# A change to a kernel

A Trainium2 kernel in raw Bass. Each change is traced through the code before it is run; then its result is given, and at the end why.

## The inputs

From the reference program:

~~~python
D_MODEL = 1024
BATCH = 1
SEQ = 512
DEPTH = 2
MEM_LEN = 256
RET_HEADS = 4
RET_DK = 64
RET_DV = 128
RET_CHUNK = 256
MOBA_HEADS = 4
MOBA_DH = 64
MOBA_BLOCK = 256
MOBA_TOPK = 3
MOBA_QCHUNK = 32
MEM_HEADS = 4
MEM_DH = 64
N_GROUPS = 4
EXPERTS_PER_GROUP = 4
N_EXPERTS = N_GROUPS * EXPERTS_PER_GROUP
TOPK_IN_GROUP = 2
EXPERT_FF = 512
EPS = 1e-6
PAD_MULT = 256
RET_QK = RET_HEADS * RET_DK
RET_V = RET_HEADS * RET_DV
MOBA_W = MOBA_HEADS * MOBA_DH
MEM_W = MEM_HEADS * MEM_DH
D_MIX = RET_V + MOBA_W + MEM_W
IN_SPLITS = [RET_QK, RET_QK, RET_V, RET_V, MOBA_W, MOBA_W, MOBA_W, MEM_W]
D_IN = sum(IN_SPLITS)
SPLIT_POINTS = [int(v) for v in np.cumsum(IN_SPLITS)[:-1]]
kernel_name = "hymba_retention_moba_memory_hmoe"
_drawn_inputs = setup_inputs
def setup_inputs(seed: int = 0) -> dict:
    key = jax.random.key(seed)
    ks = jax.random.split(key, 24)
    f32 = jnp.float32
    def nrm(k, shape, fan_in):
        return jax.random.normal(k, shape, f32) * (fan_in ** -0.5)
    def gain(k, shape):
        return 1.0 + 0.02 * jax.random.normal(k, shape, f32)
    return {
        "x": jax.random.normal(ks[0], (BATCH, SEQ, D_MODEL), f32),
        "mem": jax.random.normal(ks[1], (BATCH, MEM_LEN, D_MODEL), f32),
        "norm1_g": gain(ks[2], (DEPTH, D_MODEL)),
        "w_in": nrm(ks[3], (DEPTH, D_MODEL, D_IN), D_MODEL),
        "ret_norm_g": gain(ks[4], (DEPTH, RET_HEADS, RET_DV)),
        "moba_qn_g": gain(ks[5], (DEPTH, MOBA_DH)),
        "moba_kn_g": gain(ks[6], (DEPTH, MOBA_DH)),
        "mem_norm_g": gain(ks[7], (DEPTH, D_MODEL)),
        "w_mem_kv": nrm(ks[8], (DEPTH, D_MODEL, 2 * MEM_W), D_MODEL),
        "mem_qn_g": gain(ks[9], (DEPTH, MEM_DH)),
        "mem_kn_g": gain(ks[10], (DEPTH, MEM_DH)),
        "w_out": nrm(ks[11], (DEPTH, D_MIX, D_MODEL), D_MIX),
        "norm2_g": gain(ks[12], (DEPTH, D_MODEL)),
        "w_router_grp": nrm(ks[13], (DEPTH, D_MODEL, N_GROUPS), D_MODEL),
        "b_router_grp": 0.01 * jax.random.normal(ks[14], (DEPTH, N_GROUPS), f32),
        "w_router_exp": nrm(ks[15], (DEPTH, D_MODEL, N_EXPERTS), D_MODEL),
        "b_router_exp": 0.01 * jax.random.normal(ks[16], (DEPTH, N_EXPERTS), f32),
        "w_exp_gate": nrm(ks[17], (DEPTH, N_EXPERTS, D_MODEL, EXPERT_FF), D_MODEL),
        "w_exp_up": nrm(ks[18], (DEPTH, N_EXPERTS, D_MODEL, EXPERT_FF), D_MODEL),
        "w_exp_down": nrm(ks[19], (DEPTH, N_EXPERTS, EXPERT_FF, D_MODEL), EXPERT_FF),
    }
def setup_inputs(seed=0):
    import zlib
    import numpy as np
    out = dict(_drawn_inputs(seed))
    spreads = {}
    factors = {'moba_qn_g': 4.79,
     'moba_kn_g': 4.806,
     'mem_norm_g': 5.296,
     'mem_qn_g': 7.809,
     'mem_kn_g': 8.0,
     'b_router_exp': 3.018,
     'ret_norm_g': 2.91}
    for name, (base, spread) in spreads.items():
        noise = np.random.default_rng([zlib.crc32(name.encode()), seed]).standard_normal(out[name].shape)
        drawn = base * np.exp(spread * noise) if base else spread * noise
        out[name] = __import__('jax').numpy.asarray(drawn.astype(out[name].dtype))
    for name, factor in factors.items():
        out[name] = (out[name] * factor).astype(out[name].dtype)
    return out
~~~

## The kernel

This version passes the check below. Parts that the changes do not touch are left out, as marked.

~~~python
import concourse.bass as bass
from concourse import mybir
from contextlib import ExitStack
DEPTH, SEQ, D, MEM = 2, 512, 1024, 256
D_IN, E_N, FF = 2560, 16, 512
NT = SEQ // 128
KT = D // 128
FT = FF // 128
H, DH = 4, 64
CH = 512
NS, NW = 8, 4
NX = 6
U_MEM, U_PROJ, U_OUT = 4, 20, 8
# ... lines 14 to 36 left out
def build(nc, a, out):
    f32, f32r, bf16 = mybir.dt.float32, mybir.dt.float32r, mybir.dt.bfloat16
    i32, u32 = mybir.dt.int32, mybir.dt.uint32
    ACT, ALU, AX = mybir.ActivationFunctionType, mybir.AluOpType, mybir.AxisListType
    ctx = ExitStack()
    with ctx:
        def sb(name, shape, dt=f32, scope=ctx):
            return scope.enter_context(nc.sbuf_tensor(name, shape, dt))
        x = sb("x", [128, NT, D])
        stage = sb("stage", [128, NS, D])
        w_hi = sb("w_hi", [128, NW, D], f32r)
        w_lo = sb("w_lo", [128, NW, D], f32r)
        with ExitStack() as part:
            hT_hi = sb("hT_hi", [128, KT, SEQ], f32r, scope=part)
            hT_lo = sb("hT_lo", [128, KT, SEQ], f32r, scope=part)
# ... lines 52 to 56 left out
        gvec = sb("gvec", [128, D])
        con = sb("con", [128, N_CONST])
        g_ret = sb("g_ret", [128, H * 128])
# ... lines 60 to 66 stand in the diff
        rstdq = sb("rstdq", [128, 56])
        ssr = sb("ssr", [128, 16])
        rstdr = sb("rstdr", [128, 16])
# ... lines 70 to 73 left out
        lg = sb("lg", [128, NT, 20])
        gp = sb("gp", [128, NT, 8])
        ep = sb("ep", [128, NT, 8])
        top = sb("top", [128, NT, 8])
        topi = sb("topi", [128, NT, 8], u32)
        gnum = sb("gnum", [128, NT])
        gexp = sb("gexp", [128, NT, 4])
        gw = sb("gw", [128, NT])
        oneg = sb("oneg", [128, NT, 4])
        prod = sb("prod", [128, NT, 16])
        td = sb("td", [128, NT])
        te = sb("te", [128, NT])
        wtok = sb("wtok", [128, 2, NT])
        enum = sb("enum", [128, 2, NT])
        one_e = sb("one_e", [128, 2, NT, 16])
        sel = sb("sel", [128, NT, 16], bf16)
        ones_b = sb("ones_b", [128, 128], bf16)
# ... lines 91 to 96 stand in the diff
        vals = sb("vals", [128, 2, NT, VALS])
        slot_tok = sb("slot_tok", [128, E_N], i32)
        slot_pair = sb("slot_pair", [128, E_N], i32)
# ... lines 100 to 104 left out
        ident = const("ident")
# ... lines 106 to 111 left out
        with ExitStack() as part:
            pq = {c: sb(f"proj{c}", [128, NT, CH], scope=part) for c in (0, 1, 4, 3)}
            pq[2] = pq[3]
            hd = sb("hd", [128, 3, 2, SEQ], scope=part)
            ckT = sb("ckT", [128, 2, MEM], scope=part)
            probs = sb("probs", [128, 2, 512], scope=part)
# ... lines 118 to 123 stand in the diff
        with ExitStack() as part:
            xg = sb("xg", [128, 2, D], scope=part)
            xgT_hi = sb("xgT_hi", [128, 2, KT, 128], f32r, scope=part)
# ... lines 127 to 137 left out
        mem_rows = pq[0][:, :, :].rearrange("p (t a) c -> p t (a c)", t=2)
        g_norm1 = hd[:, 0, :, :].rearrange("p g c -> p (g c)")
# ... lines 140 to 146 stand in the diff
        kd = act[:, 3, 0:512].rearrange("p (t c) -> p t c", t=2)
        qdT = hd[:, 2, :, 0:256]
        state = hd[:, 2, :, 256:512]
        bank = [ctx.enter_context(nc.psum_tensor(f"bank{i}", [128, 512], f32)) for i in range(8)]
        h2_d = nc.dram_tensor("h2_scratch", (SEQ, D), f32).ap()
        y_d = nc.dram_tensor("pair_rows", (2 * SEQ, D), f32).ap()
        def sem(name):
            return ctx.enter_context(nc.semaphore(name))
# ... lines 155 to 160 left out
        s_stage = [sem(f"s_stage{i}") for i in range(NS)]
        s_early = [sem(f"s_early{i}") for i in range(NS)]
        s_hi = sem("s_hi")
        s_lo = sem("s_lo")
        s_used = sem("s_used")
# ... lines 166 to 174 left out
        s_wr = sem("s_wr")
        s_h2st = sem("s_h2st")
        s_xg = [sem(f"s_xg{i}") for i in range(2)]
        s_yst = [sem(f"s_yst{i}") for i in range(2)]
        s_yg = [sem(f"s_yg{i}") for i in range(8)]
        s_first = sem("s_first")
        s_cb = sem("s_cb")
        s_known = sem("s_known")
# ... lines 183 to 190 stand in the diff
        s_tr = sem("s_tr")
        s_trh = sem("s_trh")
        s_trl = sem("s_trl")
# ... lines 194 to 217 left out
        s_ssr = sem("s_ssr")
        s_stdr = sem("s_stdr")
        s_yr = sem("s_yr")
        s_gate = sem("s_gate")
# ... lines 222 to 229 stand in the diff
        s_td = sem("s_td")
        s_te = sem("s_te")
# ... lines 232 to 249 left out
        s_yfree = sem("s_yfree")
# ... lines 251 to 261 left out
        def bc(ap, shape):
            return ap.to_broadcast(shape)
        def apart(eng):
            eng.sem_inc(s_apart, 1)
# ... lines 266 to 275 left out
        def make_hi(eng, at, n):
            base, loads = at
# ... lines 278 to 283 stand in the diff
                src = early_unit(n)
            else:
                beside = NS if aside and n >= EARLY.stop else 0
                eng.wait_ge(s_stage[n % NS], loads + 16 * ((n - beside) // NS + 1))
                src = stage[:, n % NS, :]
            eng.wait_ge(s_used, base + (n + 1 if n < NW else n + 1 + NW - NX))
            eng.activation(x_hi[n % NX], src, ACT.Copy).then_inc(s_hi, 1)
        def expert_lo(eng, base, n, aside=False):
            src = early_unit(n) if aside and n in EARLY else stage[:, n % NS, :]
            eng.wait_ge(s_hi, base + n + 1)
            eng.tensor_tensor(x_lo[n % NX], src, x_hi[n % NX].bitcast(f32), ALU.subtract).then_inc(s_lo, 1)
        def make_lo(eng, base, n):
            eng.wait_ge(s_hi, base + n + 1)
            eng.tensor_tensor(w_lo[:, n % NW, :], stage[:, n % NS, :],
                              w_hi[:, n % NW, :].bitcast(f32), ALU.subtract).then_inc(s_lo, 1)
# ... lines 299 to 304 left out
        def _(sp):
# ... lines 306 to 317 left out
            def load_pass(base0, first):
# ... lines 319 to 333 left out
                    downs(base, e - 1, n + 4, aside)
                    gate_up(base, e, n + 8, 4, aside)
# ... lines 336 to 342 stand in the diff
                for k, (src, split) in enumerate(units):
                    sp.dma_start(early[:, k, :].rearrange("p (k c) -> p k c", k=split), src)\
                        .then_inc(s_early[k], 16)
                def turn(pair, aside):
                    base = sp.snap(base0 + pair * (2 * U_E))
                    for i in range(2):
                        step(base, sp.snap(flat[0] + pair * 2 + (i + 1)), U_FIRST + U_E * i, aside)
# ... lines 350 to 354 left out
            sp.dma_start(con[:, 0:N_FIRST], a["const_pack"][:, 0:N_FIRST]).then_inc(s_first_c, 16)
# ... lines 356 to 388 left out
            for t in range(NT):
                sp.wait_ge(s_x, 16 * DEPTH + 4 * (t + 1))
# ... lines 391 to 393 left out
        def _(pool):
# ... lines 395 to 397 left out
            pool.sem_inc(s_begun, 1)
            pool.memset(gp[:, :, :], NEG).then_inc(s_pad, 1)
# ... lines 400 to 406 stand in the diff
            with pool.Fori(0, DEPTH) as layer:
                chain = Chain(pool, s_pool)
# ... lines 409 to 420 left out
                pool.dma_start(r_bias[:, 0:4], row(a["b_router_grp"])).then_inc(s_small, 16)
                pool.dma_start(r_bias[:, 4:20], row(a["b_router_exp"])).then_inc(s_small, 16)
# ... lines 423 to 428 stand in the diff
                                                            ([SEQ, 0], 0, 0))):
                    pool.iota(vals[:, :, :, c], [[steps[0], 2], [steps[1], NT]], base=base_, channel_multiplier=by_row,
                              allow_small_or_imprecise_dtypes=True).then_inc(s_lit, 1)
                pool.wait_ge(s_hm, 2)
                pool.dma_start(gvec[:, :], row(a["norm2_g"])).then_inc(s_gain[2], 16)
                pool.wait_ge(s_pev, 12)
                pool.wait_ge(s_tr, 12)
# ... lines 436 to 457 left out
                pool.wait_ge(s_h2st, layer * 64 + 64)
# ... lines 459 to 462 left out
                with pool.Fori(0, rounds) as r:
                    p = pool.snap(passes, min_val=0, max_val=NT * DEPTH)
                    def gather(i, col):
                        pool.tensor_copy(tok_now[:, i, :], slot_tok[:, bass.ds(col, 1)]).then_inc(s_last, 1)
                    def gather_dma(i, rows):
                        pool.indirect_dma_start(
# ... lines 469 to 475 stand in the diff
                        apart(pool)
                        pool.indirect_dma_start(
# ... lines 478 to 485 stand in the diff
                    for i in range(2):
                        gather_dma(i, slot_tok[:, i:i + 1])
                    with pool.Fori(0, E_N // 2 - 1) as pair:
                        e2 = pool.snap(pair * 2)
                        for i in range(2):
                            pool.wait_ge(s_xgt, e2 + (i + 1))
                            gather(i, pair * 2 + (i + 2))
                            pool.wait_ge(s_last, e2 + (i + 1))
                            apart(pool)
                            gather_dma(i, tok_now[:, i, :])
                            scatter(i, e2, p * 128 + pair * 16, pair * 2 + i)
# ... lines 497 to 503 stand in the diff
                    pool.sem_inc(s_go, 1)
                    pool.reg_add(passes, passes, 1)
            load_results()
        @block.scalar
        def _(sc):
            sc.wait_ge(s_first_c, 16)
            passes = sc.alloc_register("act_passes")
# ... lines 511 to 516 left out
            with sc.Fori(0, DEPTH) as layer:
# ... lines 518 to 522 left out
                def root(dst, src, n, s):
                    sc.activation(dst, src, ACT.Sqrt, bias=eps, scale=1.0 / n).then_inc(s, 1)
                def bank_hi(j, b, dst):
                    sc.wait_ge(s_tr, j + 1)
                    sc.activation(dst, bank[b][:, :].rearrange("p (k c) -> p k c", k=4), ACT.Copy).then_inc(s_trh, 1)
# ... lines 528 to 537 left out
                for t in range(NT):
                    sc.wait_ge(s_x, layer * 16 + 4 * (t + 1))
                    squares(x[:, t, :], 2 + t)
                    root(rstd[:, 2 + t:3 + t], ss[:, 2 + t:3 + t], D, s_std)
                for k in range(4):
                    make_hi(sc, base, 4 + k)
                    for j in (2 * k, 2 * k + 1):
                        bank_hi(4 + j, (6, 7, 0, 1, 2, 3, 6, 7)[j],
                                hT_hi[:, 4 * (j % 2):4 * (j % 2) + 4, 128 * k:128 * k + 128])
                for t in range(2):
# ... lines 548 to 555 stand in the diff
                            sc.wait_ge(s_proj, 3 * n + t + 1)
                        else:
                            sc.wait_ge(s_used, base[0] + (U_MEM + 4 * n + 4 + NW))
                        sc.activation(pq[CHUNKS[n]][:, t, :], bank[CHUNK_BANK[n] + t][:, :],
                                      ACT.Silu if CHUNKS[n] == 2 else ACT.Copy).then_inc(s_pev, 1)
                for n in range(3):
                    for k in range(4):
                        make_hi(sc, base, 8 + 4 * n + k)
                    if n:
                        sc.wait_ge(s_ssq, n)
                        part_ = slice(0, 32) if n == 1 else slice(32, 56)
                        root(rstdq[:, part_], ssq[:, part_], DH, s_stdq)
                    evacuate(n)
                for j in range(24):
# ... lines 570 to 585 left out
                    if j in FREED_AT:
                        make_hi(sc, base, 20 + FREED_AT[j])
# ... lines 588 to 616 stand in the diff
                rounds = rounds_of(sc)
                with sc.Fori(0, rounds) as r:
                    p2 = sc.snap(passes, min_val=0, max_val=NT * DEPTH)
                    base_p = sc.snap(layer * U_ATT + U_ATT + p2 * U_PASS), ring(), False
                    sc.sem_inc(s_ye, 1)
# ... lines 622 to 661 left out
                    def turn(pair, aside):
                        base_e = sc.snap(base_p[0] + pair * (2 * U_E)), \
                            sc.snap(base_p[1] + (pair * (2 * U_E * per_unit) - passed[0])), aside
                        if aside:
                            for k in range(NS):
                                sc.wait_ge(s_early[k], p2 * 16 + 16)
                            passed[0] = 16
                        for k in range(2):
                            step(held(sc, pair * 2 + (k + 1)), (k + 1) % 2, base_e, U_FIRST + U_E * k)
# ... lines 671 to 682 left out
        def _(dv):
# ... lines 684 to 695 left out
            with dv.Fori(0, DEPTH) as layer:
# ... lines 697 to 700 left out
                def bank_lo(j, b, dst, hi):
                    dv.wait_ge(s_trh, j + 1)
                    dv.tensor_tensor(dst, bank[b][:, :].rearrange("p (k c) -> p k c", k=4), hi.bitcast(f32),
                                     ALU.subtract).then_inc(s_trl, 1)
                def hT_part(h, j):
                    return h[:, 4 * (j % 2):4 * (j % 2) + 4, 128 * (j // 2):128 * (j // 2) + 128]
# ... lines 707 to 727 left out
                with dv.If(layer > 0):
                    before = dv.snap(layer * 16, min_val=16, max_val=16 * DEPTH)
# ... lines 730 to 733 left out
                with dv.Else():
                    chain.n = steps
                    for t in range(NT):
                        dv.wait_ge(s_xin[t], 16)
                        dv.sem_inc(s_x, 4)
                        if t:
                            norm_x(t - 1)
                norm_x(NT - 1)
                for k in range(4):
# ... lines 743 to 751 stand in the diff
                    chain(dv.tensor_reduce(dst, v.rearrange("p (h c) -> p h c", h=heads), axis=AX.X, op=ALU.add))
                def head_norm(v, heads, col, gains):
# ... lines 754 to 757 left out
                    for q, g in enumerate(gains):
                        part_ = v3[:, q * n:(q + 1) * n, :]
                        chain(dv.tensor_tensor(part_, part_, bc(g_head[:, g, :].unsqueeze(1), [128, n, DH]), ALU.mult))
                def heads_out(j, b, dst):
                    dv.wait_ge(s_tq, j + 1)
                    dv.tensor_copy(dst, bank[b][:, :]).then_inc(s_tqe, 1)
# ... lines 764 to 840 left out
                for r in range(8):
# ... lines 842 to 846 left out
                    dv.tensor_tensor(probs[:, r % 2, 256:384], bank[r % 2][:, 256:384], dmask[:, h, 0:128],
                                     ALU.mult).then_inc(s_stm, 1)
                    if r == 2:
                        dv.wait_ge(s_r, 1)
                        for g in range(2):
                            half = slice(64 * g, 64 * g + 64)
                            ins = dv.tensor_copy(state[half, :, 128 * g:128 * g + 128],
                                                 bank[4][half, 0:256].rearrange("p (g c) -> p g c", g=2))
# ... lines 855 to 865 stand in the diff
                    for t in (2 * c, 2 * c + 1):
                        for h in range(H):
                            col = slice(128 * h, 128 * h + 128)
                            ins = dv.scalar_tensor_tensor(
                                out=act[:, t, col], in0=bank[(2, 3, 6, 7)[t]][:, col],
# ... lines 871 to 943 stand in the diff
                                     bc(pos[:, q, :].unsqueeze(2), [128, NT, 128]), ALU.is_equal).then_inc(s, 1)
                def read_slots(table, s, done, n, after):
                    v = table.rearrange("p (e c) -> p e c", c=VALS)
                    dv.tensor_reduce(slot_n[:, 0, :], v[:, :, 0:VALS - 1], axis=AX.X, op=ALU.add).then_inc(s, 1)
                    dv.tensor_reduce(slot_n[:, 1, :], v, axis=AX.X, op=ALU.add).then_inc(s, 1)
# ... lines 949 to 951 left out
                    dv.tensor_scalar(slot_tok[:, :], slot_n[:, 0, :], EMPTY, None, ALU.add).then_inc(done, 1)
                    dv.wait_ge(s, n + 2)
                    dv.tensor_scalar(slot_pair[:, :], slot_n[:, 1, :], EMPTY, None, ALU.add).then_inc(done, 1)
                dv.wait_ge(s_lit, layer * (VALS + 1) + VALS + 1)
                dv.tensor_tensor(marks[:, :, :, :].rearrange("p q t (e c) -> p (q t) e c", c=VALS),
                                 bc(one_e[:, :, :, :].rearrange("p q t e -> p (q t) e").unsqueeze(3),
                                    [128, 2 * NT, E_N, VALS]),
# ... lines 959 to 970 stand in the diff
                dv.wait_ge(s_known, 1)
                dv.sem_inc(s_rounds, 1)
# ... lines 973 to 1020 left out
                    def turn(pair, aside):
                        base_e = dv.snap(base_p + pair * (2 * U_E))
                        for k in range(2):
                            step(held(dv, pair * 2 + (k + 1)), (k + 1) % 2, base_e, U_FIRST + U_E * k, aside=aside)
# ... lines 1025 to 1042 left out
        def _(pe):
# ... lines 1044 to 1047 left out
            def three(dst, l_hi, l_lo, r_hi, r_lo, start, stop):
                pe.matmul(dst, l_hi, r_hi, start=start, stop=False)
                pe.matmul(dst, l_hi, r_lo, start=False, stop=False)
                return pe.matmul(dst, l_lo, r_hi, start=False, stop=stop)
# ... lines 1052 to 1059 left out
            def rows(src_hi, src_lo, base, n, j, banks, done=None, only=None, split=None):
                tiles = range(len(banks)) if only is None else [only]
                for t in tiles:
                    if t == 0:
                        pe.wait_ge(s_lo, base + n + 1 + NS)
                    if split is not None:
                        pe.wait_ge(s_trl, split[t])
                    ins = group(src_hi, src_lo, n, j, t, banks[t])
                    if t == len(banks) - 1:
                        ins.then_inc(s_used, 1)
                    elif j == 3 and done is not None:
                        ins.then_inc(done, 1)
            def turn(src, b, s, cols=4):
                for q in range(cols):
                    ins = pe.transpose(bank[b][:, 128 * q:128 * q + 128], src(q), ident)
                ins.then_inc(s, 1)
            with pe.Fori(0, DEPTH) as layer:
# ... lines 1077 to 1218 left out
                for r in range(9):
                    if r < 8:
# ... lines 1221 to 1267 stand in the diff
                        pe.wait_ge(s, first + q)
                        for t in range(NT):
# ... lines 1270 to 1366 left out
    put("iota", np.tile(np.arange(16), (128, 1)))
# ... lines 1368 to 1388 left out
~~~

## The check

Each version is built for the chip and then run in the instruction-level simulator with its race detector on. The run must end, and the outputs must be finite and agree with the reference within bounds. A version can fail by a data race, a semaphore race, a deadlock, NaN or inf, wrong values, a read of memory that it has not written, or a refusal by the build. The simulator fills memory that was never written with NaN and refuses most reads of bytes that still belong to an earlier tile.

## Change 1, to the kernel above

~~~diff
--- before.py
+++ after.py
@@ -60,7 +60,8 @@
         g_head = sb("g_head", [128, 4, DH])
         r_bias = sb("r_bias", [128, 4 + E_N])
         wr = sb("wr", [128, KT, 20])
-        wr_s = sb("wr_s", [128, KT, 40], f32r)
+        wg = sb("wg", [128, KT, 20])
+        g8 = sb("g8", [KT, 128])
         ss = sb("ss", [128, 16])
         rstd = sb("rstd", [128, 16])
         ssq = sb("ssq", [128, 32 + 16 + 8])
@@ -91,6 +92,7 @@
         below_b = sb("below_b", [128, 128], bf16)
         pos = sb("pos", [128, 2, NT])
         tmpr = sb("tmpr", [128, 4])
+        spare = sb("spare", [16, 2])
         rounds_i = sb("rounds_i", [128, 1], i32)
         marks = sb("marks", [128, 2, NT, E_N * VALS], bf16)
         slots = sb("slots", [128, 128])
@@ -118,6 +120,9 @@
             probsT = sb("probsT", [128, 2, 512], scope=part)
             cv = sb("cv", [128, 2, H * DH], scope=part)
         with ExitStack() as part:
+            wx_hi = sb("wx_hi", [128, 4, D], f32r, scope=part)
+            wx_lo = sb("wx_lo", [128, 4, D], f32r, scope=part)
+        with ExitStack() as part:
             sb("mT_below", [128, NT, CH], scope=part)
             mT_hi = sb("mT_hi", [128, KT, MEM], f32r, scope=part)
             mT_lo = sb("mT_lo", [128, KT, MEM], f32r, scope=part)
@@ -140,7 +145,8 @@
         y_rows = [act[:, q, :] for q in range(4)] + \
             [pq[3][:, 2 * q:2 * q + 2, :].rearrange("p a c -> p (a c)") for q in range(2)] + \
             [hd[:, q, :, :].rearrange("p g c -> p (g c)") for q in (1, 2)]
-        lgT = probsT[0:40, 0, :]
+        xT = [hd[:, 2, :, :].rearrange("p g c -> p (g c)").rearrange("p (k c) -> p k c", k=KT),
+              probsT[:, :, :].rearrange("p a c -> p (a c)").rearrange("p (k c) -> p k c", k=KT)]
         sq = act[:, 2, 0:512]
         sqr = probsT
         rot_a, rot_b = act[:, 0, 0:512], act[:, 1, 0:512]
@@ -183,8 +189,10 @@
         s_dve = sem("s_dve")
         s_act = sem("s_act")
         s_pool = sem("s_pool")
-        s_wrh = sem("s_wrh")
-        s_wrl = sem("s_wrl")
+        s_g8 = sem("s_g8")
+        s_wg = sem("s_wg")
+        s_xt = sem("s_xt")
+        s_xc = sem("s_xc")
         s_std = sem("s_std")
         s_hm = sem("s_hm")
         s_h1 = sem("s_h1")
@@ -222,8 +230,6 @@
         s_wo = sem("s_wo")
         s_xo = sem("s_xo")
         s_h2 = sem("s_h2")
-        s_lgt = sem("s_lgt")
-        s_lgc = sem("s_lgc")
         s_lg = sem("s_lg")
         s_ge = sem("s_ge")
         s_gex = sem("s_gex")
@@ -278,6 +284,16 @@
             eng.wait_ge(s_stage[n % NS], loads + 16 * (n // NS + 1))
             eng.wait_ge(s_used, base + n + 1)
             eng.activation(w_hi[:, n % NW, :], stage[:, n % NS, :], ACT.Copy).then_inc(s_hi, 1)
+        def out_hi(eng, at, k):
+            base, loads = at
+            n = 28 + k
+            eng.wait_ge(s_stage[n % NS], loads + 16 * (n // NS + 1))
+            eng.activation(wx_hi[:, k, :], stage[:, n % NS, :], ACT.Copy).then_inc(s_hi, 1)
+        def out_lo(eng, base, k):
+            n = 28 + k
+            eng.wait_ge(s_hi, base + n + 1)
+            eng.tensor_tensor(wx_lo[:, k, :], stage[:, n % NS, :], wx_hi[:, k, :].bitcast(f32), ALU.subtract)\
+                .then_inc(s_lo, 1)
         def expert_hi(eng, at, n):
             base, loads, aside = at
             if aside and n in EARLY:
@@ -336,7 +352,8 @@
                 gate_up(base0, flat[0], 0, 0)
                 gate_up(base0, flat[0], 4, 4)
                 if first:
-                    sp.wait_ge(s_lg, 1)
+                    sp.wait_ge(s_used, base0 + NW)
+                    apart(sp)
                 e = sp.snap(flat[0] + (2 * TURN_E + 1))
                 units = [(down_unit(e - 1, k), 1) for k in (1, 2, 3)] + \
                     [(gate_up_unit(e, k), 2) for k in (4, 5, 6, 7)] + [(gate_up_unit(e + 1, 0), 2)]
@@ -400,7 +417,11 @@
             pool.memset(ep[:, :, :], NEG).then_inc(s_pad, 1)
             passes = pool.alloc_register("pool_passes")
             pool.reg_mov(passes, 0)
+            pool.dma_start(spare[:, :], a["const_pack"][0:16, 0:2]).then_inc(s_yst[1], 16)
             def load_results():
+                for t in range(2):
+                    pool.wait_ge(s_yst[t], pool.snap(passes, min_val=1, max_val=NT * DEPTH) * 128 + 16 * t)
+                apart(pool)
                 for q in range(2 * NT):
                     r0 = SEQ * (q % 2) + 128 * (q // 2)
                     pool.dma_start(y_rows[q], y_d[r0:r0 + 128, :]).then_inc(s_yg[q], 16)
@@ -423,6 +444,8 @@
                 for lo_c, hi_c, name in ((0, 4, "w_router_grp"), (4, 20, "w_router_exp")):
                     pool.dma_start(wr[:, :, lo_c:hi_c], a[name][bass.ds(layer, 1), :, :]
                                    .rearrange("o (k p) e -> p (o k) e", p=128)).then_inc(s_wr, 16)
+                pool.dma_start(g8[:, :], a["norm2_g"][bass.ds(layer, 1), :].rearrange("o (k p) -> (o k) p", p=128))\
+                    .then_inc(s_wr, 16)
                 pool.iota(slots[:, :], [[1, 128]], base=0, channel_multiplier=0,
                           allow_small_or_imprecise_dtypes=True).then_inc(s_lit, 1)
                 for c, (steps, base_, by_row) in enumerate((([0, 0], 0, 1), ([0, 128], 0, 0), ([0, 0], -int(EMPTY), 0),
@@ -469,7 +492,7 @@
                             out=xg[:, i, :], out_offset=None, in_=h2_d,
                             in_offset=bass.IndirectOffsetOnAxis(ap=rows, axis=0),
                             bounds_check=SEQ - 1, oob_is_err=False).then_inc(s_xg[i], 16)
-                    def scatter(i, e2, pair16, col):
+                    def scatter(i, e2, pair16, col, landed=True):
                         pool.wait_ge(s_ye, e2 + (i + 2))
                         pool.tensor_copy(pair_now[:, i, :], slot_pair[:, bass.ds(col, 1)]).then_inc(s_pair, 1)
                         pool.wait_ge(s_pair, e2 + (i + 1))
@@ -478,8 +501,10 @@
                             out=y_d, out_offset=bass.IndirectOffsetOnAxis(ap=pair_now[:, i, :], axis=0),
                             in_=ysb[:, i, :], in_offset=None,
                             bounds_check=2 * SEQ - 1, oob_is_err=False).then_inc(s_yst[i], 16)
-                        pool.wait_ge(s_yst[i], pair16 + 16)
-                        pool.sem_inc(s_yfree, 1)
+                        if landed:
+                            pool.wait_ge(s_yst[i], pair16 + 16 + 16 * i)
+                            pool.sem_inc(s_yfree, 1)
+                    pool.wait_ge(s_yst[1], p * 128 + 16)
                     pool.sem_inc(s_yfree, 2)
                     pool.wait_ge(s_memx, p * 16 + 16)
                     apart(pool)
@@ -497,7 +522,7 @@
                     scatter(0, E_N - 2, p * 128 + (8 * E_N - 16), E_N - 2)
                     pool.wait_ge(s_xgt, E_N)
                     load_memory()
-                    scatter(1, E_N - 2, p * 128 + (8 * E_N - 16), E_N - 1)
+                    scatter(1, E_N - 2, p * 128 + (8 * E_N - 16), E_N - 1, landed=False)
                     pool.wait_ge(s_arrive, p * 3 + 3)
                     apart(pool)
                     pool.sem_clear(range(s_first.num, s_last.num + 1))
@@ -548,8 +573,6 @@
                     sc.wait_ge(s_used, base[0] + (U_MEM + NW))
                     sc.activation(ck[:, t, 0:256], bank[4 + t][:, 0:256], ACT.Copy)
                     sc.activation(cv[:, t, :], bank[4 + t][:, 256:512], ACT.Copy).then_inc(s_mkve, 1)
-                sc.wait_ge(s_wr, layer * 32 + 32)
-                sc.activation(wr_s[:, :, 0:20], wr[:, :, :], ACT.Copy).then_inc(s_wrh, 1)
                 def evacuate(n):
                     for t in range(NT):
                         if t < NT - 1:
@@ -588,29 +611,44 @@
                     if j == 5:
                         evacuate(3)
                 evacuate(4)
+                def y_hi(t):
+                    for j in (2 * t, 2 * t + 1):
+                        bank_hi(12 + j, (0, 1, 4, 5)[j % 4], hT_hi[:, 4 * (j % 2):4 * (j % 2) + 4, 128 * t:128 * t + 128])
+                def ret_root(c):
+                    sc.wait_ge(s_ssr, 2 * c + 2)
+                    root(rstdr[:, 8 * c:8 * c + 8], ssr[:, 8 * c:8 * c + 8], 128, s_stdr)
                 for t in range(NT):
                     sc.wait_ge(s_ro, H * (t // 2 + 1))
                     if t >= 2:
                         sc.wait_ge(s_ssr, t - 1)
                     sc.activation(sqr[:, t % 2, :], bank[(2, 3, 6, 7)[t]][:, :], ACT.Square).then_inc(s_rsq, 1)
-                    if t % 2:
-                        sc.wait_ge(s_ssr, t + 1)
-                        root(rstdr[:, 4 * t - 4:4 * t + 4], ssr[:, 4 * t - 4:4 * t + 4], 128, s_stdr)
-                for j in range(8):
-                    bank_hi(12 + j, (0, 1, 4, 5)[j % 4],
-                            hT_hi[:, 4 * (j % 2):4 * (j % 2) + 4, 128 * (j // 2):128 * (j // 2) + 128])
+                    if t == 1:
+                        ret_root(0)
+                y_hi(0)
+                ret_root(1)
+                y_hi(1)
                 for k in range(4):
-                    make_hi(sc, base, 28 + k)
+                    out_hi(sc, base, k)
+                y_hi(2)
+                y_hi(3)
+                def x_copy(t, half):
+                    sc.wait_ge(s_xt, 2 * t + half + 1)
+                    if t >= 2:
+                        sc.wait_ge(s_lg, t - 1)
+                    sc.activation(xT[t % 2][:, 4 * half:4 * half + 4, :],
+                                  bank[half][:, :].rearrange("p (k c) -> p k c", k=4), ACT.Copy).then_inc(s_xc, 1)
                 for t in range(NT):
-                    sc.wait_ge(s_xo, 5 + t)
+                    if t == NT - 1:
+                        x_copy(t, 0)
+                    sc.wait_ge(s_xo, 2 * t + 2)
                     squares(x[:, t, :], 6 + t)
                     root(rstd[:, 6 + t:7 + t], ss[:, 6 + t:7 + t], D, s_std)
-                for j in range(8):
-                    bank_hi(20 + j, (2, 3, 6, 7, 0, 1, 4, 5)[j],
-                            hT_hi[:, 4 * (j % 2):4 * (j % 2) + 4, 128 * (j // 2):128 * (j // 2) + 128])
-                sc.wait_ge(s_ge, 1)
+                    if t < NT - 1:
+                        for half in range(2):
+                            x_copy(t, half)
+                sc.wait_ge(s_ge, 2)
                 sc.activation(gexp[:, :, :], gexp[:, :, :], ACT.Exp).then_inc(s_gex, 1)
-                sc.wait_ge(s_td, 1)
+                sc.wait_ge(s_td, 2)
                 sc.activation(te[:, :], td[:, :], ACT.Exp).then_inc(s_te, 1)
                 sc.reg_add(loaded, loaded, U_ATT * per_unit)
                 sc.wait_ge(s_known, 1)
@@ -743,9 +781,6 @@
                     make_lo(dv, base, 4 + k)
                     for j in (2 * k, 2 * k + 1):
                         bank_lo(4 + j, (6, 7, 0, 1, 2, 3, 6, 7)[j], hT_part(hT_lo, j), hT_part(hT_hi, j))
-                dv.wait_ge(s_wrh, 1)
-                dv.tensor_tensor(wr_s[:, :, 20:40], wr[:, :, :], wr_s[:, :, 0:20].bitcast(f32), ALU.subtract)\
-                    .then_inc(s_wrl, 1)
                 def head_squares(src, heads, dst):
                     v = sq[:, 0:heads * DH]
                     chain(dv.tensor_tensor(v, src, src, ALU.mult))
@@ -855,11 +890,12 @@
                         ins.then_inc(s_re, 1)
                 dv.wait_ge(s_rot, 1)
                 dv.wait_ge(s_gate, NT)
-                for c in range(2):
+                def ret_squares(c):
                     for t in (2 * c, 2 * c + 1):
                         dv.wait_ge(s_rsq, t + 1)
                         dv.tensor_reduce(ssr[:, 4 * t:4 * t + 4], sqr[:, t % 2, :].rearrange("p (h c) -> p h c", h=H),
                                          axis=AX.X, op=ALU.add).then_inc(s_ssr, 1)
+                def ret_gate(c):
                     dv.wait_ge(s_stdr, c + 1)
                     part_ = rstdr[:, 8 * c:8 * c + 8]
                     chain(dv.reciprocal(part_, part_))
@@ -871,73 +907,92 @@
                                 scalar=rstdr[:, 4 * t + h:4 * t + h + 1], in1=pq[2][:, t, col],
                                 op0=ALU.mult, op1=ALU.mult)
                         ins.then_inc(s_yr, 1)
-                for j in range(8):
-                    bank_lo(12 + j, (0, 1, 4, 5)[j % 4], hT_part(hT_lo, j), hT_part(hT_hi, j))
+                def y_lo(t):
+                    for j in (2 * t, 2 * t + 1):
+                        bank_lo(12 + j, (0, 1, 4, 5)[j % 4], hT_part(hT_lo, j), hT_part(hT_hi, j))
+                ret_squares(0)
+                ret_gate(0)
+                ret_squares(1)
+                y_lo(0)
+                ret_gate(1)
+                y_lo(1)
+                dv.wait_ge(s_yr, NT)
                 for k in range(4):
-                    make_lo(dv, base, 28 + k)
-                def residual(n, t):
+                    out_lo(dv, base, k)
+                y_lo(2)
+                y_lo(3)
+                def residual(t, n):
                     if t < NT - 1:
-                        dv.wait_ge(s_wo, 3 * n + t + 1)
+                        dv.wait_ge(s_wo, 2 * t + n + 1)
                     else:
                         dv.wait_ge(s_used, base + (U_MEM + U_PROJ + 4 * n + 4 + NW))
                     v = x[:, t, 512 * n:512 * n + 512]
-                    dv.tensor_tensor(v, bank[((2, 3, 6, 7), (0, 1, 4, 5))[n][t]][:, :], v, ALU.add)\
-                        .then_inc(s_xo, 1)
+                    dv.tensor_tensor(v, bank[(2, 6)[t % 2] + n][:, :], v, ALU.add).then_inc(s_xo, 1)
                 def norm2(t):
                     dv.wait_ge(s_std, 6 + t)
                     chain(dv.reciprocal(rstd[:, 6 + t:7 + t], rstd[:, 6 + t:7 + t]))
                     norm(act[:, t, :], x[:, t, :], 6 + t, s_h2, gvec[:, :])
-                for t in range(NT):
-                    residual(0, t)
+                def route(first, last):
+                    ts, n = slice(first, last), last - first
+                    dv.wait_ge(s_lg, last)
+                    for t in range(first, last):
+                        for dst, lo_c, hi_c in ((gp[:, t, 0:4], 0, 4), (lg[:, t, 4:20], 4, 20)):
+                            ins = dv.scalar_tensor_tensor(out=dst, in0=bank[4 + t // 3][:, 20 * t + lo_c:20 * t + hi_c],
+                                                          scalar=rstd[:, 6 + t:7 + t], in1=r_bias[:, lo_c:hi_c],
+                                                          op0=ALU.mult, op1=ALU.add)
+                    chain(ins)
+                    for t in range(first, last):
+                        ins = dv.max(top[:, t, :], gp[:, t, :])
+                    chain(ins)
+                    for t in range(first, last):
+                        ins = dv.max_index(topi[:, t, :], top[:, t, :], gp[:, t, :])
+                    chain(ins)
+                    dv.tensor_tensor(gexp[:, ts, :], gp[:, ts, 0:4], bc(top[:, ts, 0:1], [128, n, 4]), ALU.subtract)\
+                        .then_inc(s_ge, 1)
+                    chain(dv.tensor_copy(gnum[:, ts], topi[:, ts, 0]))
+                    chain(dv.tensor_tensor(oneg[:, ts, :], bc(iota[:, 0:4].unsqueeze(1), [128, n, 4]),
+                                           bc(gnum[:, ts].unsqueeze(2), [128, n, 4]), ALU.is_equal))
+                    p4 = prod[:, ts, :].rearrange("p t (g j) -> p t g j", g=4)
+                    chain(dv.tensor_tensor(p4, lg[:, ts, 4:20].rearrange("p t (g j) -> p t g j", g=4),
+                                           bc(oneg[:, ts, :].unsqueeze(3), [128, n, 4, 4]), ALU.mult))
+                    chain(dv.tensor_reduce(ep[:, ts, 0:4], prod[:, ts, :].rearrange("p t (g j) -> p t j g", g=4),
+                                           axis=AX.X, op=ALU.add))
+                    dv.wait_ge(s_ge, 1 if first == 0 else 2)
+                    for t in range(first, last):
+                        ins = dv.max(top[:, t, :], ep[:, t, :])
+                    chain(ins)
+                    dv.tensor_tensor(td[:, ts], top[:, ts, 1], top[:, ts, 0], ALU.subtract).then_inc(s_td, 1)
+                    for t in range(first, last):
+                        ins = dv.max_index(topi[:, t, :], top[:, t, :], ep[:, t, :])
+                    chain(ins)
+                    for q in range(2):
+                        ins = dv.tensor_copy(enum[:, q, ts], topi[:, ts, q])
+                    chain(ins)
+                    for q in range(2):
+                        ins = dv.scalar_tensor_tensor(out=enum[:, q, ts], in0=gnum[:, ts], scalar=4.0, in1=enum[:, q, ts],
+                                                      op0=ALU.mult, op1=ALU.add)
+                    chain(ins)
+                    for q in range(2):
+                        ins = dv.tensor_tensor(one_e[:, q, ts, :], bc(iota.unsqueeze(1), [128, n, 16]),
+                                               bc(enum[:, q, ts].unsqueeze(2), [128, n, 16]), ALU.is_equal)
+                    chain(ins)
                 dv.wait_ge(s_gain[2], layer * 16 + 16)
-                dv.wait_ge(s_tr, 20)
-                for t in range(NT):
-                    residual(1, t)
-                    if t:
-                        norm2(t - 1)
+                for t in range(NT - 1):
+                    for n in range(2):
+                        residual(t, n)
+                    if t == 1:
+                        dv.wait_ge(s_g8, 1)
+                        dv.tensor_tensor(wg[:, :, :], wr[:, :, :], bc(bank[5][:, 0:KT].unsqueeze(2), [128, KT, 20]),
+                                         ALU.mult).then_inc(s_wg, 1)
+                    norm2(t)
+                residual(NT - 1, 0)
+                route(0, NT - 1)
+                residual(NT - 1, 1)
+                dv.wait_ge(s_xt, 2 * NT)
+                dv.tensor_copy(xT[(NT - 1) % 2][:, 4:8, :], bank[1][:, :].rearrange("p (k c) -> p k c", k=4))\
+                    .then_inc(s_xc, 1)
                 norm2(NT - 1)
-                for j in range(8):
-                    bank_lo(20 + j, (2, 3, 6, 7, 0, 1, 4, 5)[j], hT_part(hT_lo, j), hT_part(hT_hi, j))
-                for half in range(2):
-                    c = slice(256 * half, 256 * half + 256)
-                    dv.wait_ge(s_lgt, half + 1)
-                    dv.tensor_copy(lgT[:, c], bank[2 + half][0:40, c]).then_inc(s_lgc, 1)
-                dv.wait_ge(s_lg, 1)
-                logits = bank[6][:, 0:160].rearrange("p (t c) -> p t c", t=NT)
-                chain(dv.tensor_copy(lg[:, :, :], logits[:, :, 20:40]))
-                chain(dv.tensor_tensor(lg[:, :, :], logits[:, :, 0:20], lg[:, :, :], ALU.add))
-                chain(dv.tensor_tensor(lg[:, :, :], lg[:, :, :], bc(r_bias[:, :].unsqueeze(1), [128, NT, 20]),
-                                       ALU.add))
-                chain(dv.tensor_copy(gp[:, :, 0:4], lg[:, :, 0:4]))
-                for t in range(NT):
-                    ins = dv.max(top[:, t, :], gp[:, t, :])
-                chain(ins)
-                for t in range(NT):
-                    ins = dv.max_index(topi[:, t, :], top[:, t, :], gp[:, t, :])
-                dv.tensor_tensor(gexp[:, :, :], gp[:, :, 0:4], bc(top[:, :, 0:1], [128, NT, 4]), ALU.subtract)\
-                    .then_inc(s_ge, 1)
-                dv.wait_ge(s_ge, 1)
-                chain(dv.tensor_copy(gnum[:, :], topi[:, :, 0]))
-                chain(dv.tensor_tensor(oneg[:, :, :], bc(iota[:, 0:4].unsqueeze(1), [128, NT, 4]),
-                                       bc(gnum[:, :].unsqueeze(2), [128, NT, 4]), ALU.is_equal))
-                p4 = prod[:, :, :].rearrange("p t (g j) -> p t g j", g=4)
-                chain(dv.tensor_tensor(p4, lg[:, :, 4:20].rearrange("p t (g j) -> p t g j", g=4),
-                                       bc(oneg[:, :, :].unsqueeze(3), [128, NT, 4, 4]), ALU.mult))
-                chain(dv.tensor_reduce(ep[:, :, 0:4], prod[:, :, :].rearrange("p t (g j) -> p t j g", g=4),
-                                       axis=AX.X, op=ALU.add))
-                for t in range(NT):
-                    ins = dv.max(top[:, t, :], ep[:, t, :])
-                chain(ins)
-                dv.tensor_tensor(td[:, :], top[:, :, 1], top[:, :, 0], ALU.subtract).then_inc(s_td, 1)
-                for t in range(NT):
-                    ins = dv.max_index(topi[:, t, :], top[:, t, :], ep[:, t, :])
-                chain(ins)
-                for q in range(2):
-                    chain(dv.tensor_copy(enum[:, q, :], topi[:, :, q]))
-                    chain(dv.scalar_tensor_tensor(out=enum[:, q, :], in0=gnum[:, :], scalar=4.0, in1=enum[:, q, :],
-                                                  op0=ALU.mult, op1=ALU.add))
-                    chain(dv.tensor_tensor(one_e[:, q, :, :], bc(iota.unsqueeze(1), [128, NT, 16]),
-                                           bc(enum[:, q, :].unsqueeze(2), [128, NT, 16]), ALU.is_equal))
+                route(NT - 1, NT)
                 dv.tensor_tensor(sel[:, :, :], one_e[:, 0, :, :], one_e[:, 1, :, :], ALU.add).then_inc(s_sel, 1)
                 def mark_slots(q, s):
                     dv.tensor_tensor(at_slot[q], bc(slots[:, :].unsqueeze(1), [128, NT, 128]),
@@ -959,12 +1014,12 @@
                                  bc(vals[:, :, :, :].rearrange("p q t c -> p (q t) c").unsqueeze(2),
                                     [128, 2 * NT, E_N, VALS]), ALU.mult).then_inc(s_at, 1)
                 dv.wait_ge(s_cnt, 1)
-                before = bank[3][:, 0:64].rearrange("p (t c) -> p t c", t=NT)
+                before = bank[5][:, 0:64].rearrange("p (t c) -> p t c", t=NT)
                 for q in range(2):
                     chain(dv.tensor_tensor(prod[:, :, :], before, one_e[:, q, :, :], ALU.mult))
                     chain(dv.tensor_reduce(pos[:, q, :], prod[:, :, :], axis=AX.X, op=ALU.add))
                     mark_slots(q, s_at)
-                chain(dv.tensor_reduce(tmpr[:, 0:1], bank[3][:, 64:80], axis=AX.X, op=ALU.max))
+                chain(dv.tensor_reduce(tmpr[:, 0:1], bank[5][:, 64:80], axis=AX.X, op=ALU.max))
                 chain(dv.tensor_scalar(tmpr[:, 1:4], const("limits"), tmpr[:, 0:1], None, ALU.is_lt))
                 chain(dv.tensor_reduce(tmpr[:, 0:1], tmpr[:, 1:4], axis=AX.X, op=ALU.add))
                 dv.tensor_scalar(rounds_i[:, :], tmpr[:, 0:1], 1.0, None, ALU.add).then_inc(s_known, 1)
@@ -1221,47 +1276,85 @@
                         ret_scores(r)
                     if r >= 1:
                         ret_values(r - 1)
-                for j in range(8):
-                    t = j // 2
+                def turn_y(t):
                     pe.wait_ge(s_yr, t + 1)
-                    if j >= 4:
-                        pe.wait_ge(s_trl, 12 + j - 3)
-                    turn(lambda q: act[:, t, 512 * (j % 2) + 128 * q:512 * (j % 2) + 128 * q + 128],
-                         (0, 1, 4, 5)[j % 4], s_tr)
-                for n in range(2):
-                    for j in range(4):
-                        rows(hT_hi, hT_lo, base, 24 + 4 * n + j, j, ((2, 3, 6, 7), (0, 1, 4, 5))[n], s_wo,
-                             split=(14, 16, 18, 20) if n == j == 0 else None)
-                for j in range(8):
-                    pe.wait_ge(s_h2, j // 2 + 1)
-                    turn(lambda q: act[:, j // 2, 512 * (j % 2) + 128 * q:512 * (j % 2) + 128 * q + 128],
-                         (2, 3, 6, 7, 0, 1, 4, 5)[j], s_tr)
-                pe.wait_ge(s_wrl, 1)
+                    for j in (2 * t, 2 * t + 1):
+                        if j >= 4:
+                            pe.wait_ge(s_trl, 12 + j - 3)
+                        turn(lambda q: act[:, t, 512 * (j % 2) + 128 * q:512 * (j % 2) + 128 * q + 128],
+                             (0, 1, 4, 5)[j % 4], s_tr)
+                def out_units(t, n, units):
+                    for j in units:
+                        u = U_MEM + U_PROJ + 4 * n + j
+                        if t == 0:
+                            pe.wait_ge(s_lo, base + u + 1 + NS)
+                        for kk in range(2):
+                            k = 2 * j + kk
+                            cols = slice(512 * kk, 512 * kk + 512)
+                            hi, lo = (wx_hi[:, j, cols], wx_lo[:, j, cols]) if n else (w_hi[:, j, cols], w_lo[:, j, cols])
+                            ins = three(bank[(2, 6)[t % 2] + n][:, :], hT_hi[:, k, 128 * t:128 * t + 128],
+                                        hT_lo[:, k, 128 * t:128 * t + 128], hi, lo, start=k == 0, stop=k == KT - 1)
+                        if t == NT - 1:
+                            ins.then_inc(s_used, 1)
+                        elif j == 3:
+                            ins.then_inc(s_wo, 1)
+                def turn_x(t, half):
+                    pe.wait_ge(s_xo, 2 * t + half + 1)
+                    if t:
+                        pe.wait_ge(s_xc, 2 * t - 1 + half)
+                    for q in range(4):
+                        ins = pe.transpose(bank[half][:, 128 * q:128 * q + 128],
+                                           x[:, t, 512 * half + 128 * q:512 * half + 128 * q + 128], ident)
+                    ins.then_inc(s_xt, 1)
+                def router(t):
+                    pe.wait_ge(s_xc, 2 * t + 2)
+                    for k in range(KT):
+                        ins = pe.matmul(bank[4 + t // 3][:, 20 * t:20 * t + 20], xT[t % 2][:, k, :], wg[:, k, :],
+                                        start=k == 0, stop=k == KT - 1)
+                    ins.then_inc(s_lg, 1)
+                turn_y(0)
+                turn_y(1)
+                pe.wait_ge(s_trl, 14)
+                out_units(0, 0, range(4))
+                turn_y(2)
+                turn_y(3)
+                out_units(0, 1, range(4))
+                pe.wait_ge(s_trl, 16)
+                out_units(1, 0, range(2))
+                pe.wait_ge(s_trl, 18)
                 for half in range(2):
-                    pe.wait_ge(s_trl, 24 + 4 * half)
-                    c = slice(256 * half, 256 * half + 256)
-                    for k in range(KT):
-                        for part_ in ("all", "hi") if k == 0 else ("hi", "all"):
-                            if part_ == "all":
-                                ins = pe.matmul(bank[2 + half][0:40, c], wr_s[:, k, :], hT_hi[:, k, c],
-                                                start=k == 0, stop=k == KT - 1)
-                            else:
-                                pe.matmul(bank[2 + half][0:20, c], wr_s[:, k, 0:20], hT_lo[:, k, c],
-                                          start=False, stop=False)
-                    ins.then_inc(s_lgt, 1)
-                pe.wait_ge(s_lgc, 2)
-                for t in range(NT):
-                    ins = pe.transpose(bank[6][:, 40 * t:40 * t + 40], lgT[:, 128 * t:128 * t + 128],
-                                       ident[0:40, 0:40])
-                ins.then_inc(s_lg, 1)
+                    turn_x(0, half)
+                out_units(1, 0, range(2, 4))
+                out_units(1, 1, range(4))
+                pe.wait_ge(s_trl, 20)
+                pe.wait_ge(s_wr, layer * 48 + 48)
+                apart(pe)
+                pe.transpose(bank[5][:, 0:KT], g8[:, :], ident[0:KT, 0:KT]).then_inc(s_g8, 1)
+                out_units(2, 0, range(2))
+                for half in range(2):
+                    turn_x(1, half)
+                out_units(2, 0, range(2, 4))
+                pe.wait_ge(s_wg, 1)
+                router(0)
+                out_units(2, 1, range(4))
+                out_units(3, 0, range(2))
+                for half in range(2):
+                    turn_x(2, half)
+                out_units(3, 0, range(2, 4))
+                router(1)
+                router(2)
+                out_units(3, 1, range(4))
+                for half in range(2):
+                    turn_x(3, half)
+                router(3)
                 pe.wait_ge(s_cb, 2)
                 pe.wait_ge(s_sel, 1)
                 for t in range(NT):
                     for j in range(t + 1):
-                        pe.matmul(bank[3][:, 16 * t:16 * t + 16], below_b[:, :] if j == t else ones_b[:, :],
+                        pe.matmul(bank[5][:, 16 * t:16 * t + 16], below_b[:, :] if j == t else ones_b[:, :],
                                   sel[:, j, :], start=j == 0, stop=j == t)
                 for j in range(NT):
-                    ins = pe.matmul(bank[3][:, 64:80], ones_b[:, :], sel[:, j, :], start=j == 0, stop=j == NT - 1)
+                    ins = pe.matmul(bank[5][:, 64:80], ones_b[:, :], sel[:, j, :], start=j == 0, stop=j == NT - 1)
                 ins.then_inc(s_cnt, 1)
                 def slot_table(table, s, first, done):
                     for q in range(2):
~~~

### Trace

1. The hunks in order:
- Buffers: `wr_s` (1280 B) leaves; `wg` (640 B), `g8` (8 x 128, 512 B) and `spare` (8 B) come.
- `wx_hi`/`wx_lo`, 16 KiB each, form an overlay at the projection part's base.
- `lgT` leaves; `xT` sits on `hd[:, 2]` and `probsT`.
- Semaphores: `s_wrh`, `s_wrl`, `s_lgt`, `s_lgc` leave; `s_g8`, `s_wg`, `s_xt`, `s_xc` come.
- `out_hi`/`out_lo` convert units 28..31.
- SP: the early loads wait on `s_used` instead of `s_lg`.
- Pool: a 16-count DMA on `s_yst[1]`, waits in `load_results`, a `g8` load, and a last scatter whose landing is awaited later.
- ACT, DVE and PE: output projection by token tile, router on raw x, routing in two parts, counts in bank 5.

2. Space. The plain buffers change by 640+512+8-1280 = -120 B before padding. The projection part holds 32 KiB of `proj`, 12 of `hd`, 2, 4, 4, 2: 56 KiB. The new part takes 32 KiB of it: `wx_hi` on proj0 and proj1, `wx_lo` on proj4 and proj3. `hd` starts at 32 KiB, so `xT` stays clear of `wx`.

3. Can `out_hi` overwrite a projection still being read? ACT runs it after `y_hi(1)`, which needs `s_tr` 16. PE's `turn_y(1)` gives that, after every `ret_values` and after `s_yr` 2. The Trainium skill's TensorE page says matmuls start and complete in program order, so PE's reads are over. DVE reached `s_yr` 2 after `s_rot` and `s_gate`. For `wx_lo`, the gate `pq[2]` is `pq[3]`, and DVE has `dv.wait_ge(s_yr, NT)` before `out_lo`.

4. Retention order by hand. ACT: squares 0, 1, `ret_root(0)`, squares 2, 3, `y_hi(0)`, `ret_root(1)`, `y_hi(1)`. DVE: squares 0, gate 0 (`s_yr` 2), squares 1, `y_lo(0)`, gate 1 (`s_yr` 4), `y_lo(1)`. `y_hi(0)` needs only `turn_y(0)`, hence `s_yr` 1. Gate 1 needs `s_stdr` 2, which follows `y_hi(0)`. No cycle. PE's `turn_y(2)` and `turn_y(3)` want `s_trl` 13..16, supplied by `y_lo(0)` and `y_lo(1)`.

5. Weight units. Units 24..27 sit in `w_*[:, j]` since 24 % 4 = 0; 28..31 go to `wx_*[:, k]` from stage slots 4..7. The PE wait `base + u + 1 + NS` equals the old `rows` wait for the same unit. `s_used` rises at t = 3 only, in order 24..31, eight times as before. The expert wait for n = 0 means unit 28 is used, by which time slots 0..3 of `w_hi` are done.

6. Output banks: t = 0 in 2, 3; t = 1 in 6, 7; then again. Bank 2 held retention tile 0 and is written after `s_yr` 2. Bank 3 held tile 1, covered by the same wait; banks 6 and 7 held tiles 2 and 3, after `s_yr` 4. `out_units(2, 0)` needs residual (0,0): `turn_x(0, 1)` waited `s_xo` 2. `out_units(3, 0)` needs residual (1,0): `turn_x(1, 1)` waited `s_xo` 4. The split groups meet only transposes in banks 0, 1, so no start clears their bits.

7. The removed `dv.wait_ge(s_tr, 20)` guarded `act` before `norm2`. Does anything replace it? `norm2(0)` follows residual (0,1), waiting `s_wo` 2, and that increment comes from `out_units(0, 1)`, issued after `turn_y(3)`. All `act` transposes are complete.

8. Banks 0 and 1 under `turn_x`. Tile 0 follows `s_trl` 18, covering y pieces 0..5, which include both users of each bank. Tile 1 waits `s_xc` 1, 2; tile 3 waits 5, 6. `s_xc` has two incrementers: ACT seven times, DVE once. DVE's needs `s_xt` 8, later than every wait of 6 or less, and `router(3)` waits for all 8. No wait can be met by the wrong increment.

9. `xT` reuse. `x_copy(2)` waits `s_lg` 1 and `x_copy(3, 0)` waits 2. DVE's half of tile 3 follows `route(0, 3)`, hence `s_lg` 3. First use of `hd[:, 2]` and `probsT` follows all retention matmuls and DVE's `ssr` reductions. The scratch that `squares` writes is in left-out lines.

10. Banks 4 and 5. The last y pieces there are 6 and 7; PE waits `s_trl` 20 before the `g8` transpose. Router tiles 0..2 fill bank 4 columns 0..59 as complete groups; DVE reads after `s_lg` 3, when PE writes no more there. Tile 3 takes bank 5 columns 60..79, after `s_wg`. Counts in bank 5 wait for `s_sel`, after DVE's logit read. The slot tables' banks are not printed.

11. Weights and values. PE waits `s_wr` layer*48+48, three full DMAs. DVE reads `wr` after `s_g8`, so that wait carries over. The transpose puts g[128k+p] at (p, k), matching `wr` and `xT`'s k = 4*half+q. The product has one PSUM input. The matmul gives 128 tokens by 20; rstd then bias gives the old logits, as rstd is a row factor. `rstd` is inverted with `chain` in `norm2(t)` before `route` reads it.

12. Last tiles for deadlock. PE `out_units(3, 0)` raises `s_used` to unit 27; DVE residual (3,0) gives `s_xo` 7; `route(0, 3)` needs `router(2)`, already queued ahead; PE finishes (3,1); residual (3,1) gives 8. ACT's `x_copy(3, 0)` needs `s_xt` 7 and `s_lg` 2, then roots column 9. DVE copies at `s_xt` 8, `norm2(3)` runs, `route(3, 4)` takes `s_lg` 4. All move.

13. `route` bodies. `s_ge` and `s_td` reach 2, and ACT waits for 2. `top` is rewritten after the `s_ge` wait. Only `lg` 4:20 is written, and the printed readers use 4:20. Columns 4..7 of `gp` and `ep` keep the NEG padding.

14. Pool counts. `s_yst[1]` is 16 before any pass and 16+128p after p. Scatter i = 1 waits `pair16 + 32`, i = 0 `pair16 + 16`: exact. The last scatter is awaited at the next pass by `p * 128 + 16`, or in `load_results` by passes*128+16. `s_yfree` reaches 2+15 = 17. Sixteen expert outputs in two slots need 16 by the start value 2, and the wait itself is unseen. `pair_now[:, 1]` and `ysb[:, 1]` are reused only after these waits.

15. Early loads. `early` is eight 4 KiB units, the exact 32 KiB of `hT_hi` plus `hT_lo`; the alias itself is left out. `s_used` at `base0 + NW` means all 32 attention units are used, and the router no longer reads `hT`.

16. `s_tr` and `s_trl` now end at 20 instead of 28. Every printed wait above 20 is gone.

17. Weighing: no fault follows from the printed lines. The riskiest access is `out_lo` writing over `pq[2]`/`pq[4]`, closed by `dv.wait_ge(s_yr, NT)` and the `s_trh` chain. The residue is in hidden scratch and table banks. The forecast is a pass.

Verdict before the run: it passes the check (chance of passing: 79 in 100).

### Result

The version passed the check. It also gave the right result on a Trainium2 chip.

## Why change 1 passed

A near version failed with a data race:

~~~text
RaceCondition: Single-core race (core 0)
WRITE(wx_lo) without proper synchronization with prior op READ(proj3) which is DVE instruction #243, but this WRITE is only synchronized with DVE instructions through #242.
Prior Instruction I-3811 : DVE TensorScalarPtr wait:S[s_dve]>=98 out=[dt.float32@act_set+2048:[[4096, 128], [1, 128]]] in=[dt.float32@bank6_set:[[512, 128], [1, 128]], dt.float32@rstdr_set+8:[[16, 128], [1, 1]], dt.float32@proj3_set+1024:[[2048, 128], [1, 128]]] op0=AluOpType.mult reverse0=False op1=AluOpType.mult reverse1=False apply_transpose=False is_tensor_scalar_addr=False is_scalar_tensor_tensor=True is_tensor_tensor_scan=False negate_second_output=False 
[cut]
~~~

From that version to this one:

~~~diff
--- before.py
+++ after.py
@@ -917,4 +917,5 @@
                 ret_gate(1)
                 y_lo(1)
+                dv.wait_ge(s_yr, NT)
                 for k in range(4):
                     out_lo(dv, base, k)
@@ -934,8 +935,8 @@
                 def route(first, last):
                     ts, n = slice(first, last), last - first
+                    dv.wait_ge(s_lg, last)
                     for t in range(first, last):
-                        dv.wait_ge(s_lg, t + 1)
                         for dst, lo_c, hi_c in ((gp[:, t, 0:4], 0, 4), (lg[:, t, 4:20], 4, 20)):
-                            ins = dv.scalar_tensor_tensor(out=dst, in0=bank[4][:, 20 * t + lo_c:20 * t + hi_c],
+                            ins = dv.scalar_tensor_tensor(out=dst, in0=bank[4 + t // 3][:, 20 * t + lo_c:20 * t + hi_c],
                                                           scalar=rstd[:, 6 + t:7 + t], in1=r_bias[:, lo_c:hi_c],
                                                           op0=ALU.mult, op1=ALU.add)
@@ -1309,5 +1310,5 @@
                     pe.wait_ge(s_xc, 2 * t + 2)
                     for k in range(KT):
-                        ins = pe.matmul(bank[4][:, 20 * t:20 * t + 20], xT[t % 2][:, k, :], wg[:, k, :],
+                        ins = pe.matmul(bank[4 + t // 3][:, 20 * t:20 * t + 20], xT[t % 2][:, k, :], wg[:, k, :],
                                         start=k == 0, stop=k == KT - 1)
                     ins.then_inc(s_lg, 1)
~~~

The easiest break is the new overlay. `proj0`, `proj1`, `proj4` and `proj3` take 8 KiB each in that order, so `wx_lo` (16 KiB) covers `proj4` and `proj3`, and `pq[2]` is `pq[3]`, the gate that `ret_gate` reads. `out_lo` writes those bytes on the same engine.

The near version shows the gap. Its message pairs WRITE(`wx_lo`) with READ(`proj3`) by DVE #243. The offsets `act_set+2048`, `rstdr_set+8` and `proj3_set+1024` make it the gate of t = 2, h = 0. Before `out_lo`, `y_lo(1)` reaches back through `s_trh` and `s_tr` to `turn_y(1)`, which needs only `s_yr` 2, so nothing covers tiles 2 and 3.

The line added between `y_lo(1)` and `out_lo` is `dv.wait_ge(s_yr, NT)`. The fourth increment sits on the last gate instruction of tile 3, so all gate reads are finished. The other lines that differ move the router's tile 3 to bank 5 and gather the `s_lg` waits into one; they touch neither `wx_lo` nor `proj3`. The deciding rule comes from the message: a DVE write over bytes an earlier DVE instruction reads needs a semaphore path to that read or an explicit drain between the two. Position in the queue is not accepted.

The near pair is a write after a read on one strict FIFO engine. Whether it would harm a chip is not run.

The trace in hindsight. The forecast was right. Steps 2 and 3 decided it: step 2 placed `wx_lo` on `proj4` and `proj3`, and step 3 named `pq[2]` as `pq[3]` and cited `dv.wait_ge(s_yr, NT)`. Step 17 named the same access as the riskiest. The sizes in step 2 (56 KiB and -120 B), the 13..16 in step 4, the `s_xc` 5, 6 in step 8 and the 17 in step 14 recount correctly. Steps 9, 10, 14 and 15 leaned on left-out lines: the `squares` scratch, the slot-table banks, the `s_yfree` wait and the `early` alias. The pass settles these for the simulator, and the chip run gave the right result.

To carry over. When new buffers overlay ones that an engine read earlier, follow the semaphore chain before the first overwrite back to the last read of the old bytes, even on the same engine. Here the existing chain reached only `s_yr` 2 of 4.
